# A change to a kernel

A Trainium2 kernel in raw Bass. Each change is traced through the code before it is run; then its result is given, and at the end why.

## The inputs

From the reference program:

~~~python
D_MODEL = 2048
BATCH = 1
SEQ = 512
DEPTH = 1
DEC_BATCH = 8
DEC_SEQ = 8
PAST_LEN = 512
PAGE_SIZE = 128
H_RET = 8
DK_RET = 128
DV_RET = 256
RET_CHUNK = 128
H_SB = 8
D_SB = 128
SB_BLOCK = 128
SB_BIAS_INIT = -8.0
ROPE_BASE = 10000.0
EPS_RMS = 1e-6
EPS_GN = 1e-5
W_RET_QK = H_RET * DK_RET
W_RET_V = H_RET * DV_RET
W_SB = H_SB * D_SB
SPLITS = (W_RET_QK, W_RET_QK, W_RET_V, W_RET_V, W_SB, W_SB, W_SB, W_SB, D_MODEL, D_MODEL)
IN_COLS = 2 * W_RET_QK + 2 * W_RET_V + 4 * W_SB + 2 * D_MODEL
kernel_name = 'retention_stickbreaking_gated_hybrid_step'
_drawn_inputs = setup_inputs
def setup_inputs(seed: int = 0) -> dict:
    key = jax.random.key(seed)
    ks = jax.random.split(key, 14)
    n_pages = PAST_LEN // PAGE_SIZE
    n_used = DEC_BATCH * n_pages
    n_pool = n_used + n_used // 4
    f32 = jnp.float32
    x_prompt = jax.random.normal(ks[0], (BATCH, SEQ, D_MODEL), f32)
    x_sample = jax.random.normal(ks[1], (DEC_BATCH, DEC_SEQ, D_MODEL), f32)
    state_ret = 0.5 * jax.random.normal(ks[2], (DEPTH, DEC_BATCH, H_RET, DK_RET, DV_RET), f32)
    cache_sb_k = jax.random.normal(ks[3], (DEPTH, n_pool, PAGE_SIZE, H_SB, D_SB), f32)
    cache_sb_v = jax.random.normal(ks[4], (DEPTH, n_pool, PAGE_SIZE, H_SB, D_SB), f32)
    page_table = jax.random.permutation(ks[5], n_pool)[:n_used].reshape(DEC_BATCH, n_pages).astype(jnp.int32)
    norm_gain = 1.0 + 0.01 * jax.random.normal(ks[6], (DEPTH, D_MODEL), f32)
    w_in = jax.random.normal(ks[7], (DEPTH, D_MODEL, IN_COLS), f32) * D_MODEL ** -0.5
    sb_bias = SB_BIAS_INIT + 0.1 * jax.random.normal(ks[13], (DEPTH, H_SB), f32)
    ret_gn_gain = 1.0 + 0.01 * jax.random.normal(ks[8], (DEPTH, W_RET_V), f32)
    w_ret_proj = jax.random.normal(ks[9], (DEPTH, W_RET_V, D_MODEL), f32) * W_RET_V ** -0.5
    w_sb_proj = jax.random.normal(ks[10], (DEPTH, W_SB, D_MODEL), f32) * W_SB ** -0.5
    w_out = jax.random.normal(ks[11], (DEPTH, D_MODEL, D_MODEL), f32) * D_MODEL ** -0.5
    final_norm_gain = 1.0 + 0.01 * jax.random.normal(ks[12], (D_MODEL,), f32)
    return {'x_prompt': x_prompt, 'x_sample': x_sample, 'state_ret': state_ret,
            'cache_sb_k': cache_sb_k, 'cache_sb_v': cache_sb_v, 'page_table': page_table,
            'norm_gain': norm_gain, 'w_in': w_in, 'sb_bias': sb_bias, 'ret_gn_gain': ret_gn_gain,
            'w_ret_proj': w_ret_proj, 'w_sb_proj': w_sb_proj, 'w_out': w_out,
            'final_norm_gain': final_norm_gain}
def setup_inputs(seed=0):
    import zlib
    import numpy as np
    out = dict(_drawn_inputs(seed))
    spreads = {}
    factors = {'cache_sb_k': 8.0,
     'cache_sb_v': 8.0,
     'norm_gain': 3.785,
     'sb_bias': 8.0,
     'ret_gn_gain': 8.0,
     'w_sb_proj': 8.0,
     'final_norm_gain': 5.807}
    for name, (base, spread) in spreads.items():
        noise = np.random.default_rng([zlib.crc32(name.encode()), seed]).standard_normal(out[name].shape)
        drawn = base * np.exp(spread * noise) if base else spread * noise
        out[name] = __import__('jax').numpy.asarray(drawn.astype(out[name].dtype))
    for name, factor in factors.items():
        out[name] = (out[name] * factor).astype(out[name].dtype)
    return out
~~~

## The kernel

This version passes the check below. Parts that the changes do not touch are left out, as marked.

~~~python
from contextlib import ExitStack
import numpy as np
import concourse.bass as bass
from concourse import mybir
F32 = mybir.dt.float32
F32R = mybir.dt.float32r
I32 = mybir.dt.int32
ALU = mybir.AluOpType
ACT = mybir.ActivationFunctionType
P = 128
D_MODEL = 2048
SEQ = 512
NB, TS = 8, 8
NS = NB * TS
T = SEQ + NS
# ... lines 16 to 21 left out
QK = 4
# ... lines 23 to 30 left out
ZS0, ZN0, ZW = 1280, 1536, 1600
# ... lines 32 to 49 left out
PER_C = per(4, dve0=1, dve1=1, mg_in0=48, mg_in1=48, mg_used=2, t_ready=2, rh_done=2, merged=2, t_made=4)
class Tally:
    def __init__(self, eng, sems):
        self.eng, self.sems, self.n, self.loop = eng, sems, {}, None
    def value(self, name):
# ... lines 55 to 57 left out
        i, first, each, _ = self.loop
        return i * each.get(name, 0) + (n - first * each.get(name, 0))
    def take(self, name, k=1):
        self.n[name] = self.n.get(name, 0) + k
        self.eng.wait_ge(self.sems[name], self.value(name))
# ... lines 63 to 77 left out
    def enter(self, i, first, each):
        self.loop = (i, first, each, dict(self.n))
    def leave(self, turns):
        _, _, each, before = self.loop
        for name, n in self.n.items():
            one = n - before.get(name, 0)
            assert one == (each.get(name, 0) if one else 0), (name, one, each.get(name, 0))
            self.n[name] = before.get(name, 0) + one * turns
        self.loop = None
def build(nc, x_prompt, x_sample, state_ret, cache_k, cache_v, page_table, norm_gain, w_in, sb_bias, gn_gain,
# ... lines 88 to 90 left out
    with ctx:
# ... lines 92 to 95 left out
        S = {n: ctx.enter_context(nc.semaphore(n)) for n in names}
# ... lines 97 to 104 left out
        XH, _ = sb("XH", [P, KT, T], F32R)
        XL, _ = sb("XL", [P, KT, T], F32R)
        t_at = top[0]
        TH, tl_at = sb("TH", [P, 3, 8, HALF], F32R)
        TL, _ = sb("TL", [P, 3, 8, HALF], F32R)
        raw_at = top[0]
        RAW, _ = sb("RAW", [P, 5, 8, P])
        HI, _ = sb("HI", [P, 3, 8, P], F32R)
        LO, _ = sb("LO", [P, 3, 8, P], F32R)
        IDENT, _ = sb("IDENT", [P, P])
        SBB, _ = sb("SBB", [P, H])
        BIAS, _ = sb("BIAS", [P, 1])
        PT, _ = sb("PT", [1, NB * PAGES], I32)
        SSQ, _ = sb("SSQ", [P, 8])
        RSTD, _ = sb("RSTD", [P, 8])
        ws = top[0]
        XN, _ = sb("XN", [P, 5, D_MODEL], at=t_at)
        JUNK, _ = sb("JUNK", [P, D_MODEL], at=raw_at + 2 * 4096)
        QK_, at = sb("QK_", [P, 2, T], at=ws)
        VG, at = sb("VG", [P, 2, T], at=at)
        KN, _ = sb("KN", [P, 5, P], at=at)
        GS_T, _ = sb("GS_T", [P, 2, T], at=at)
        LH, at = sb("LH", [P, ZS0], F32R, at=at)
        NGB, _ = sb("NGB", [P, D_MODEL], at=at)
        RLR, _ = sb("RLR", [P, 8, T], at=at)
        RLB, _ = sb("RLB", [P, 8, T], F32R, at=at)
        KV, at = sb("KV", [P, NB, 4 * P], at=at)
        UO, _ = sb("UO", [P, 2, P], at=at)
        OV, _ = sb("OV", [P, 2, P], at=at)
        ZQ, at = sb("ZQ", [P, 4 * P], at=at)
        RHB, _ = sb("RHB", [P, 8, T], F32R, at=at)
        T1R, _ = sb("T1R", [P, 8, HALF], at=at)
        NGR, _ = sb("NGR", [1, D_MODEL], at=at)
        ZZ, at = sb("ZZ", [P, ZW + 24], at=at)
        LO_, _ = sb("LO_", [P, ZS0], F32R, at=at)
        LL, at = sb("LL", [P, ZW], at=at)
        VN, at = sb("VN", [P, 5, P], at=at)
        QS, at = sb("QS", [P, NS + 24], at=at)
        MATSR, at = sb("MATSR", [P, 2, P], F32R, at=at)
        GG, at = sb("GG", [P, T], at=at)
        KEEP, at = sb("KEEP", [P, 2, NS], at=at)
# ... lines 146 to 148 left out
        TLR, _ = sb("TLR", [P, 3, 8, HALF], at=tl_at)
# ... lines 150 to 154 left out
        RTT, _ = sb("RTT", [P, 2, T], at=at)
# ... lines 156 to 159 left out
        RVT, _ = sb("RVT", [P, 2, T], at=at)
# ... lines 161 to 165 left out
        KD, _ = sb("KD", [P, 4, P], at=at + 1024)
        KS, _ = sb("KS", [NS, P], at=at)
        KSB, _ = sb("KSB", [P, 2, P], F32R, at=at + 4096)
# ... lines 169 to 194 left out
        GT, _ = sb("GT", [P, 2, T], at=t_at + 50688)
# ... lines 196 to 199 left out
        Z = [ctx.enter_context(nc.psum_tensor(f"Z{s}", [P, 512], F32)) for s in range(4)]
        def acc(s):
            return ACC[s][:, :, 0:HALF]
        def one(ap):
            return ap.rearrange("p (o n) -> p o n", o=1)
# ... lines 205 to 210 left out
        def x_part(kh, th, low=False):
# ... lines 212 to 219 left out
        def _(sp):
            t = Tally(sp, S)
            rot = [0]
            def weights(w, col, half):
                s = rot[0] % 2
                rot[0] += 1
                t.room(f"raw_free{s}")
                src = w[half * 1024:(half + 1) * 1024, bass.ds(col, P)].rearrange("(k p) n -> p k n", p=P)
                sp.dma_start(RAW[:, s], src).then_inc(S[f"raw_in{s}"], 16)
# ... lines 229 to 238 left out
            sp.dma_start(KEEP[:, :, :].rearrange("p a n -> p (a n)"), c_mats[:, 3, :]).then_inc(S["vecs"], 16)
            sp.dma_start(SBB[:], sb_bias[0:1, :].broadcast_to([P, H])).then_inc(S["vecs"], 16)
# ... lines 241 to 275 left out
            def pair(w, c1, c2):
                upper_blocks(w, c1, c2)
                lower_blocks(w, c1, c2)
# ... lines 279 to 285 left out
            def gates_out(dst, c, buf, s):
                t.take("sig_made")
                sp.dma_start(dst[c:c + 2].rearrange("c p n -> p c n"), buf[:, :, :]).then_inc(S[f"g_out{s}"], 16)
# ... lines 289 to 357 left out
            with sp.Fori(1, 4) as i:
# ... lines 359 to 362 left out
                t.leave(3)
# ... lines 364 to 395 left out
            for k in range(4, 8):
                pair(w_in[0], C_GS + 2 * k * P, C_GS + (2 * k + 1) * P)
# ... lines 398 to 407 left out
            pair(w_in[0], C_RQ, C_RK)
            gates_out(d_gs, 12, RQK, 0)
            pair(w_in[0], C_RV, C_RV + P)
            gates_out(d_gs, 14, RG, 1)
            pair(w_in[0], C_RG, C_RG + P)
            def head_loads(h, a):
                pair(w_in[0], C_RQ + h * P, C_RK + h * P)
# ... lines 415 to 419 left out
                pair(w_in[0], C_RV + h * DV, C_RV + h * DV + P)
                states_early(h - 1)
                pair(w_in[0], C_RG + h * DV, C_RG + h * DV + P)
# ... lines 423 to 430 left out
            with sp.Fori(2, H) as i:
                t.enter(i, 2, PER_RET)
                head_loads(i, i - 1)
                t.leave(H - 2)
            a = H - 1
            for k in range(8):
                pair(w_in[0], C_GR + 2 * k * P, C_GR + (2 * k + 1) * P)
# ... lines 438 to 455 left out
                    gates_out(d_gr, 2 * (k - 2), (RQK, RCS, RQK, RG, RQK, RG)[k - 2], k % 2)
                if k == 2:
                    states_late(a)
            t.past("lo_made", 5)
            weights(w_ret[0], 0, 0)
            t.past("lo_made", 6)
            weights(w_ret[0], 0, 1)
            t.skip("lo_made", 7)
            gates_out(d_gr, 12, RQK, 0)
# ... lines 465 to 488 stand in the diff
            block_of(w_out[0], P, 0, 3, "a21_in")
            couple(6)
            block_of(w_out[0], P, 1, 4, "a22_early")
            couple(7)
            def residual(c):
                cols = slice(c * P, (c + 1) * P)
                sp.dma_start(HH[:, 0:4, cols], x_prompt[0, :, cols].rearrange("(n p) d -> p n d", p=P))\
                    .then_inc(S[f"h_in{c % 4}"], 16)
                sp.dma_start(HH[0:NS, 4, cols], x_sample.rearrange("b t n -> (b t) n")[:, cols])\
# ... lines 498 to 502 left out
            def final_weight(k):
                if k >= 2:
                    sp.wait_ge(S["weighed"], k - 1)
                src = final_gain[2 * k * P:2 * (k + 1) * P].rearrange("(o n) -> o n", o=1).broadcast_to([P, 2 * P])
                sp.dma_start(F2[:, k % 2, :], src).then_inc(S[f"fg_in{k % 2}"], 16)
            for k in range(1, 8):
                upper_blocks(w_out[0], 2 * k * P, (2 * k + 1) * P)
                if k == 1:
                    sp.wait_ge(S["lows_made"], 23)
                    sp.wait_ge(S["mg_used"], KT)
# ... lines 513 to 535 left out
        def _(pe):
            t = Tally(pe, S)
            slot, group, unsaid = [0], [0], [None]
            def quarter(xh, xl, k0, first, last, to):
                s, a = slot[0] % 4, group[0] % 2
                slot[0] += 1
                if first:
                    t.room(f"acc_read{a}")
                t.take(f"w_full{s}")
                for k in range(QK):
                    for w, x in ((HI, xh), (HI, xl), (LO, xh)):
                        for half in range(2):
                            mm = pe.matmul(ACC[a][:, half, 0:HALF], w[:, s // 2, s % 2 * QK + k, :],
                                           x[:, k0 + k, half * HALF:(half + 1) * HALF],
                                           start=first and k == 0 and w is HI and x is xh,
# ... lines 551 to 605 left out
            OPER = [(x_part(0, 0), x_part(0, 0, True)), (TH[:, 0], TL[:, 0]), (TH[:, 1], TL[:, 1]),
# ... lines 607 to 636 left out
            def pair(after, oper=OPER, hook=None):
                for n in range(7):
                    product(n, oper, hook)
                    after(n)
                t.skip("hi_made", 7)
                t.skip("lo_made", 7)
                t.skip("comb", 7)
                t.skip("p1_copied")
# ... lines 645 to 666 left out
            def suffix(j, col, later):
                n = BLK[j][1]
                for jj in (j, *later):
                    oo, m = BLK[jj]
                    for part in (LH, LO_):
                        mm = pe.matmul(Z[2][:, col + n - m:col + n], MATSR[:, 0 if jj == j else 1, :],
                                       part[:, oo:oo + m], start=jj == j and part is LH,
                                       stop=jj == (j, *later)[-1] and part is LO_)
                return mm
            def sb_attention(q):
# ... lines 677 to 706 left out
                if q == 4:
                    t.skip("l_ready", 3)
                    t.take("lh_done", 3)
# ... lines 710 to 722 left out
                if q == 7:
                    group_back()
                if q == 9:
                    t.take("a_ready", 3)
                    t.take("vn", 2)
                    t.room("z_read2")
                    for j, (o, n) in enumerate(BLK):
                        mm = pe.matmul(Z[2][:, SEQ - n:SEQ], VN[:, j, :], ZZ[:, o:o + n], start=j == 0, stop=j == 3)
                    mm.then_inc(S["z_dve2"], 1)
                if q == 9:
# ... lines 733 to 750 stand in the diff
                    t.room("z_read3")
                    for g in range(2):
                        for c in range(PAGES + 1):
                            for j in range(4):
                                b = 4 * g + j
                                if c == 0:
                                    t.take(f"v_in{b}", 64)
                                a0 = (ZS0 + c * NS if c < PAGES else ZN0) + b * TS
                                mm = pe.matmul(Z[3][32 * j:32 * j + 32, g * P:(g + 1) * P], ZZ[:, a0:a0 + 32],
# ... lines 760 to 776 left out
            def sb_head(first, new):
                for u in range(2):
                    def after(n):
                        if first and u == 0 and n in (0, 2):
                            pe.wait_ge(S["lows_made"], 3 + n // 2)
                        if first and u == 0 and n == 1:
# ... lines 783 to 787 left out
                    pair(after)
            def nothing(n):
# ... lines 790 to 798 left out
            with pe.Fori(2, H) as i:
                t.enter(i, 2, PER_SB)
                sb_head(False, True)
                t.leave(H - 2)
            sb_head(False, False)
            pair(nothing)
# ... lines 805 to 812 left out
            with pe.Fori(1, 4) as i:
                t.enter(i, 1, PER_PSB)
                for p in range(4):
                    unit(RHB, RLB, 0, "act", units=1)
                t.leave(3)
# ... lines 818 to 913 left out
            def head(attend):
                for u in range(3):
                    def after(n):
# ... lines 917 to 969 left out
            for p in range(1, 7):
                def after(n):
# ... lines 972 to 1015 left out
        def _(act):
            t = Tally(act, S)
            splits = [0]
            def split():
# ... lines 1020 to 1025 left out
                act.activation(HI[:, s // 2, s % 2 * QK:(s % 2 + 1) * QK, :], RAW[:, r, (n % 2) * QK:(n % 2 + 1) * QK, :],
                               ACT.Copy).then_inc(S[f"hi_full{s}"], 1)
            act.preload_act_table_set("natural_log_exp_and_others")
            for n in range(6):
# ... lines 1030 to 1039 left out
                if n == 0:
                    act.wait_ge(S["consts"], 32)
                    act.activation(MATSR[:, :, :], UO[:, :, :], ACT.Copy).then_inc(S["mats_r"], 1)
# ... lines 1043 to 1055 left out
            def hi(n, first=False, pos=None):
# ... lines 1057 to 1065 left out
                if first and n in (1, 2):
# ... lines 1067 to 1070 left out
                act.activation(HI[:, SLOT[pos]], RAW[:, SRC[n]], ACT.Copy).then_inc(S["hi_made"], 1)
            def pair(dst, ready, after, first=False, made=0):
                for n in range(7):
                    if n >= made:
                        hi(n, first)
                    if n == 3:
                        ready()
                        t.past("prod", 1)
                        act.activation(dst[:, 0, 0:HALF], BANK[0], ACT.Copy).then_inc(S["p1_copied"], 1)
                    after(n)
                t.skip("prod", 7)
                t.skip("sum_made", 4)
                t.skip("comb", 7)
# ... lines 1084 to 1098 left out
            def evacuate(s, dst):
                t.take(f"acc_act{s}")
                act.activation(two(dst), acc(s), ACT.Copy).then_inc(S["h0_ev"], 1)
                act.drain().then_inc(S[f"acc_read{s}"], 1)
            def softplus(lo, hi_, parts):
                act.activation(LL[:, lo:hi_], ZZ[:, lo:hi_], ACT.Abs)
                act.drain()
                act.activation(LL[:, lo:hi_], LL[:, lo:hi_], ACT.Exp, scale=-1.0)
                act.drain()
                act.activation(LL[:, lo:hi_], LL[:, lo:hi_], ACT.Ln, bias=1.0).then_inc(S["w_ln"], parts)
            def even_keys(b):
                t.take("z_act0")
                act.activation(KV[:, b, :], Z[0][:, :], ACT.Copy).then_inc(S["z_read0"], 1)
            def query_logits(copy):
                t.take("z_act3")
                act.activation(ZQ[:, :], Z[3][:, :], ACT.Copy).then_inc(S["zq_ready"], 1)
                act.drain().then_inc(S["z_read3"], 1)
            def logits_back(g):
                t.take("z_act3")
                act.activation(ZZ[:, ZS0:ZN0].rearrange("p (c b t) -> p c b t", c=PAGES, b=NB)
# ... lines 1119 to 1122 left out
            def weights_of(j):
                o, n = SEG[j]
                t.take("x_ready")
                act.activation(ZZ[:, o:o + n], ZZ[:, o:o + n], ACT.Exp).then_inc(S["a_ready"], 1)
            def sb_attention(n, a):
                if n == 2:
                    act.activation(BIAS[:, 0:1], SBB[:, bass.ds(a, 1)], ACT.Copy)
                    act.drain()
                    for g, (o, m) in enumerate(SEG):
                        t.take(f"z_act{g}")
                        act.activation(ZZ[:, o:o + m], Z[g][:, 0:m], ACT.Identity, scale=SCALE, bias=BIAS[:, 0:1])
                        act.drain().then_inc(S[f"z_read{g}"], 1)
                    t.take("z_act3")
                    act.activation(ZZ[0:NS, ZN0:ZW], Z[3][0:NS, 0:NS], ACT.Identity, scale=SCALE,
                                   bias=BIAS[0:NS, 0:1])
                    act.activation(QS[:, 0:NS], QK_[:, 0, SEQ:T], ACT.Copy).then_inc(S["qs"], 1)
                    act.drain().then_inc(S["z_read3"], 1)
                if n == 3:
                    softplus(0, ZS0, 3)
                    even_keys(0)
                if n == 4:
                    even_keys(2)
                    t.take("k_out", 32)
                    for o, m in SEG:
                        t.take("l_ready")
                        act.activation(LH[:, o:o + m], LL[:, o:o + m], ACT.Copy).then_inc(S["lh_done"], 1)
# ... lines 1149 to 1156 left out
                    act.activation(GG[:, :], GG[:, :], ACT.Ln, bias=1.0).then_inc(S["ln_made"], 1)
                if n == 6:
                    even_keys(4)
                    logits_back(0)
                if n == 7:
                    even_keys(6)
                    weights_of(0)
                if n == 8:
                    query_logits(1)
                    weights_of(1)
# ... lines 1167 to 1176 stand in the diff
                    act.activation(ZZ[0:NS, ZN0:ZW], ZZ[0:NS, ZN0:ZW], ACT.Exp).then_inc(S["a_ready"], 1)
            def new_keys():
                t.take("z_act0")
                act.activation(KN[:, 0:4, :], Z[0][:, :].rearrange("p (n d) -> p n d", n=4), ACT.Copy)\
                    .then_inc(S["kn"], 1)
                act.drain().then_inc(S["z_read0"], 1)
            def x_high(to, raw, k):
                act.wait_ge(S["t_raw"], k)
# ... lines 1185 to 1193 stand in the diff
                        sb_attention(7 * u + n, a)
                        if new and 7 * u + n == 10:
# ... lines 1196 to 1202 stand in the diff
                if q == 7:
                    x_high(TH[:, 1], TLR[:, 1], 2)
                    evacuate(1, QK_[:, 1, :])
                if q == 8:
                    x_high(TH[:, 0], TLR[:, 0], 3)
                if q == 10:
                    x_high(TH[:, 2], TLR[:, 2], 4)
                    new_keys()
                if q == 11:
                    evacuate(0, VG[:, 0, :])
# ... lines 1213 to 1224 left out
            with act.Fori(2, H) as i:
                t.enter(i, 2, PER_SB)
                sb_head(i - 1, True)
                t.leave(H - 2)
# ... lines 1229 to 1231 left out
            def branch_high(k):
                act.activation(RHB[:, k:k + 2, :], RLR[:, k:k + 2, :], ACT.Copy).then_inc(S["rh_done"], 1)
# ... lines 1234 to 1240 left out
            pair(QK_, first_out, beside_third)
# ... lines 1242 to 1250 left out
            for k in range(16):
# ... lines 1252 to 1263 left out
                act.activation(two(MO[:, s, :]), acc(s), ACT.Copy).then_inc(S["m_ready"], 1)
                act.drain().then_inc(S[f"acc_read{s}"], 1)
            def rstd(lo, hi_):
# ... lines 1267 to 1270 left out
                act.activation(NM5[:, lo:hi_], MV[:, lo:hi_, 0], ACT.Copy, scale=-1.0)
                act.drain()
                for c in range(lo, hi_):
                    act.activation(NM5[:, c:c + 1], NM5[:, c:c + 1], ACT.Copy, scale=RS5[:, c:c + 1])
# ... lines 1275 to 1281 left out
            def keys_by_sample(j):
                for k in range(2):
                    m = T_KS + 2 * j + k
                    ins = act.activation(KMB[:, :, j % 2, k, :], KSB[:, :, :].bitcast(F32), ACT.Copy,
                                         scale=TAB[:, m:m + 1])
                ins.then_inc(S["km"], 1)
# ... lines 1288 to 1302 left out
            def ret_new(n):
                if n == 8:
                    t.past("comb", 0)
                    t.settle()
                    for a, b in ((0, 64), (64, 0)):
                        ins = act.activation(RTT[b:b + 64, :, :], RQK[a:a + 64, :, :], ACT.Copy)
                    ins.then_inc(S["swapped"], 1)
                if n == 17:
                    for g, z in ((0, 2), (1, 1)):
                        t.take(f"z_act{z}")
                        act.activation(RVN[:, 0:4, g * P:(g + 1) * P], Z[z][:, :].rearrange("p (n d) -> p n d", n=4),
                                       ACT.Copy).then_inc(S["rvn"], 1)
# ... lines 1315 to 1326 left out
            def head(a):
                for u, dst in enumerate((RQK, RVT, RG)):
# ... lines 1329 to 1337 left out
                    def after(n):
# ... lines 1339 to 1348 left out
            for k in range(3, 8):
# ... lines 1350 to 1356 left out
                def after(n):
# ... lines 1358 to 1365 left out
            for u in range(8):
# ... lines 1367 to 1375 left out
                def after(n):
# ... lines 1377 to 1383 left out
            def r_high(k):
                act.activation(XH[:, k:k + 2, :], RRAW[:, k:k + 2, :], ACT.Copy).then_inc(S["rh_done"], 1)
# ... lines 1386 to 1415 left out
            def late_high(c0):
                t.take("t_ready")
                act.activation(MQH[:, 1:3, bass.ds(c0, 1), :].rearrange("p a k n -> p a (k n)"), two(MGI[:, 1, 0, :]),
                               ACT.Copy).then_inc(S["rh_done"], 1)
            def t_high(j, lo_, hi_, raws):
                act.wait_ge(S["t_made"], raws)
                act.activation(TTH[:, j, lo_:hi_, :], TRAW[:, j, lo_:hi_, :], ACT.Copy).then_inc(S["rh_done"], 1)
# ... lines 1423 to 1453 left out
            def scaled(n):
                act.activation(HH[:, n, :], HH[:, n, :], ACT.Copy, scale=RSTD[:, n:n + 1]).then_inc(S["y_act"], 1)
            for p in range(7):
                def after(n):
# ... lines 1458 to 1460 left out
                def ready():
                    if p == 0:
                        act.wait_ge(S["mg_used"], KT)
                pair((YA, YB)[p % 2], ready, after, p == 0, 4 if p == 0 else 0)
            for pos, n in enumerate(LAST):
                hi(n, False, pos)
                if pos == 2:
                    t.past("prod", 1)
                    act.activation(YB[:, 0, 0:HALF], BANK[0], ACT.Copy).then_inc(S["p1_copied"], 1)
# ... lines 1470 to 1483 left out
        def _(dve):
            t = Tally(dve, S)
            splits = [0]
            def split():
# ... lines 1488 to 1491 left out
                part = slice(s % 2 * QK, (s % 2 + 1) * QK)
                dve.tensor_tensor(LO[:, s // 2, part, :], RAW[:, r, (n % 2) * QK:(n % 2 + 1) * QK, :],
                                  HI[:, s // 2, part, :].bitcast(F32), ALU.subtract).then_inc(S[f"w_full{s}"], 1)
                if n % 2:
                    dve.drain().then_inc(S[f"raw_free{r}"], 1)
            def scale_rows(n):
                rows = P if n < 4 else NS
                dve.wait_ge(S["rs0"], n + 1)
                dve.scalar_tensor_tensor(XN[0:rows, n, :], XN[0:rows, n, :], RSTD[0:rows, n:n + 1], NGB[0:rows, :],
                                         ALU.mult, ALU.mult).then_inc(S["xs_ready"], 1)
            def scale_half(a):
                dve.wait_ge(S["rs0"], 1)
                part = slice(a * 1024, (a + 1) * 1024)
                dve.scalar_tensor_tensor(XN[:, 0, part], XN[:, 0, part], RSTD[:, 0:1], NGB[:, part],
                                         ALU.mult, ALU.mult).then_inc(S["xs_ready"], 1)
# ... lines 1507 to 1514 left out
            for n in range(5):
# ... lines 1516 to 1518 left out
                for g in range(4):
                    dve.wait_ge(S["xh_done"], 4 * n + g + 1)
                    xc = slice(n * P, n * P + rows)
                    dve.tensor_tensor(XL[:, 4 * g:4 * g + 4, xc],
                                      Z[g][:, :].rearrange("p (k n) -> p k n", k=4)[:, :, 0:rows],
                                      XH[:, 4 * g:4 * g + 4, xc].bitcast(F32), ALU.subtract).then_inc(S["xl_done"], 1)
# ... lines 1525 to 1534 left out
            def finish(dst):
                t.past("prod", -1)
                dve.tensor_tensor(dst[:, 1, 0:HALF], dst[:, 1, 0:HALF], BANK[2], ALU.add).then_inc(S["comb"], 1)
                t.past("prod", 0)
                dve.tensor_tensor(dst[:, 0, HALF:T], dst[:, 0, HALF:T], BANK[3], ALU.add).then_inc(S["comb"], 1)
                dve.drain()
            def sums(early=False):
# ... lines 1542 to 1550 left out
                dve.tensor_tensor(RAW[:, 4], RAW[:, 4 if early else 0], RAW[:, 3], ALU.subtract)
                dve.drain().then_inc(S["sum_made"], 1)
                dve.tensor_tensor(RAW[:, 2], RAW[:, 4], RAW[:, 2], ALU.add).then_inc(S["sum_made"], 1)
            def pair(dst, last, after, made=0):
                if made == 0:
                    lo(0)
                    sums()
                if last is not None:
                    finish(last)
                after(0)
                if made < 3:
                    lo(1)
                after(1)
                if made < 3:
                    lo(2)
                t.take("a12_in", 16)
                dve.tensor_tensor(RAW[:, 4], RAW[:, 1], RAW[:, 4], ALU.subtract).then_inc(S["sum_made"], 1)
                after(2)
                if made < 4:
                    lo(3)
                t.take("p1_copied")
                t.past("prod", 2)
                dve.tensor_tensor(dst[:, 0, HALF:T], dst[:, 0, 0:HALF], BANK[1], ALU.add).then_inc(S["comb"], 1)
                dve.drain()
                after(3)
                lo(4)
                t.past("prod", 3)
                dve.tensor_tensor(dst[:, 1, 0:HALF], dst[:, 0, HALF:T], BANK[2], ALU.add).then_inc(S["comb"], 1)
                dve.drain()
                after(4)
                lo(5)
                t.past("prod", 4)
                dve.tensor_tensor(dst[:, 1, HALF:T], dst[:, 1, 0:HALF], BANK[3], ALU.add).then_inc(S["comb"], 1)
                dve.tensor_tensor(dst[:, 0, HALF:T], dst[:, 0, HALF:T], BANK[3], ALU.add).then_inc(S["comb"], 1)
                after(5)
                lo(6)
                t.past("prod", 5)
                dve.tensor_tensor(dst[:, 0, 0:HALF], dst[:, 0, 0:HALF], BANK[0], ALU.add).then_inc(S["comb"], 1)
                after(6)
                t.skip("hi_made", 7)
                t.skip("prod", 7)
            def argument(to, temp, x):
                t.take("ln_made")
                dve.scalar_tensor_tensor(to[:, :, :], x[:, :, :], 0.0, temp[:, :, :], ALU.min, ALU.subtract)\
# ... lines 1595 to 1599 left out
            def rebuild(to, kh, th):
                dve.tensor_tensor(to, x_part(kh, th).bitcast(F32), x_part(kh, th, True).bitcast(F32), ALU.add)
                dve.drain()
            def x_difference(to, a, b):
                dve.tensor_tensor(to, a, b, ALU.subtract)
                dve.drain().then_inc(S["t_raw"], 1)
            def x_low(to, raw, high):
                t.take("rh_done")
                dve.tensor_tensor(to, raw, high.bitcast(F32), ALU.subtract).then_inc(S["lows_made"], 1)
# ... lines 1609 to 1611 left out
            def log_keep(lo, hi):
                t.take("w_ln")
                dve.scalar_tensor_tensor(LL[:, lo:hi], ZZ[:, lo:hi], 0.0, LL[:, lo:hi], ALU.max, ALU.add)\
                    .then_inc(S["l_raw"], 1)
            def low(dst, src, hi):
                t.take("rh_done")
                dve.tensor_tensor(dst, src, hi.bitcast(F32), ALU.subtract)
            def less_later(j):
                o, n = SEG[j]
                t.take("z_dve2")
                dve.tensor_tensor(ZZ[:, o:o + n], ZZ[:, o:o + n], Z[2][:, 0:n], ALU.subtract).then_inc(S["x_raw"], 1)
# ... lines 1623 to 1635 left out
            def sb_attention(n):
# ... lines 1637 to 1643 left out
                    odd_keys(5)
                    less_later(0)
                if n == 6:
                    odd_keys(7)
                    less_later(1)
                if n == 7:
                    t.take("ln_made")
                    dve.scalar_tensor_tensor(GG[:, :], VG[:, 1, :], 0.0, GG[:, :], ALU.min, ALU.subtract)\
                        .then_inc(S["gate_raw"], 1)
                if n == 8:
# ... lines 1654 to 1674 stand in the diff
                    t.take("z_dve2")
                    dve.tensor_tensor(GG[:, 0:SEQ], Z[2][:, :], GG[:, 0:SEQ], ALU.mult)
                    dve.drain().then_inc(S["z_read2"], 1)
                if n == 12:
                    t.take("z_dve3")
                    dve.tensor_copy(OV[:, :, :], Z[3][:, 0:256].rearrange("p (g d) -> p g d", g=2))\
                        .then_inc(S["o_ev"], 1)
                    dve.drain().then_inc(S["z_read3"], 1)
                if n == 13:
                    t.take("z_dve3")
                    by_sample = "p (b t) -> p b t"
                    dve.tensor_tensor(GG[:, SEQ:T].rearrange(by_sample, b=NB),
                                      Z[3][:, 0:256].rearrange("p (b s) -> p b s", b=NB)[:, :, 0:TS],
                                      GG[:, SEQ:T].rearrange(by_sample, b=NB), ALU.mult).then_inc(S["br"], 1)
                    dve.drain().then_inc(S["z_read3"], 1)
            def sb_head(new, first=False):
                for u, dst in enumerate((QK_, VG)):
                    def after(n):
# ... lines 1693 to 1697 left out
                    pair(dst, None if first and u == 0 else (VG, QK_)[u], after, 1 if first and u == 0 else 0)
# ... lines 1699 to 1730 left out
            dve.memset(ZZ[:, ZN0:ZW + 24], 0.0).then_inc(S["zz_set"], 1)
            dve.drain()
            sb_head(True, True)
            with dve.Fori(2, H) as i:
                t.enter(i, 2, PER_SB)
                sb_head(True)
                t.leave(H - 2)
            sb_head(False)
            def branch_low(k):
                t.take("rh_done")
                dve.tensor_tensor(RLB[:, k:k + 2, :], RLR[:, k:k + 2, :], RHB[:, k:k + 2, :].bitcast(F32), ALU.subtract)\
# ... lines 1742 to 1747 left out
            pair(QK_, VG, beside_third)
# ... lines 1749 to 1762 left out
            def silu_parts(n):
                if n == 4:
                    argument(RT, RT, RG)
                if n == 6:
                    t.take("gain_in", 16)
                    t.take("sig_made")
                    for g in range(2):
                        dve.scalar_tensor_tensor(RG[:, g, :], RG[:, g, :], GN2[:, g:g + 1], RT[:, g, :], ALU.mult, ALU.mult)
                    dve.drain().then_inc(S["gain_used"], 1)
            def prompt_states():
# ... lines 1773 to 1775 left out
                dve.scalar_tensor_tensor(SP_[:, 1, :], SP_[:, 0, :], TAB[:, T_GC:T_GC + 1], Z[1][:, DV:2 * DV],
                                         ALU.mult, ALU.add)
# ... lines 1778 to 1782 left out
                dve.scalar_tensor_tensor(SP_[:, 3, :], SP_[:, 2, :], TAB[:, T_GC:T_GC + 1], Z[2][:, DV:2 * DV],
                                         ALU.mult, ALU.add).then_inc(S["s_ready"], 1)
                dve.drain().then_inc(S["z_read2"], 1)
            def normalise(lo_, hi_, zb):
# ... lines 1787 to 1789 left out
                for c in range(lo_, hi_):
                    ins = dve.bn_aggr(MV[:, c, :], STAT[:, c, :])
                ins.then_inc(S["stat"], 1)
# ... lines 1793 to 1805 left out
            def gated_samples():
                t.take("z_dve3")
                for g in range(2):
# ... lines 1809 to 1812 left out
                    ins = dve.tensor_tensor(RT[:, g, SEQ:T].rearrange(pairs, k=2, t=TS), by_token,
                                            RG[:, g, SEQ:T].rearrange(pairs, k=2, t=TS), ALU.mult)
                ins.then_inc(S["r_ready"], 1)
# ... lines 1816 to 1841 left out
            def rotary(part):
# ... lines 1843 to 1848 left out
                if part == 2:
                    dve.tensor_tensor(RQK[:, :, :], RQK[:, :, :], RTT[:, :, :], ALU.add).then_inc(S["rot"], 1)
# ... lines 1851 to 1878 left out
            def head(a):
                for u, dst in enumerate((RQK, RVT, RG)):
                    def after(n):
# ... lines 1882 to 1889 left out
            for k in range(3, 8):
                def after(n):
# ... lines 1892 to 1900 left out
            for u in range(8):
                def after(n):
# ... lines 1903 to 1936 left out
            def operand(j, i):
                if j == 2:
                    ins = dve.tensor_tensor(raw(2, i), quarter_of(0, 1), quarter_of(0, 0), ALU.subtract)
                if j == 0:
                    ins = dve.tensor_tensor(raw(0, i), quarter_of(1, 1), raw(2, i), ALU.subtract)
                if j == 1:
                    ins = dve.tensor_tensor(raw(1, i), quarter_of(1, 1), quarter_of(0, 1), ALU.subtract)
                if j == 3:
                    ins = dve.tensor_tensor(raw(3, i), quarter_of(1, 0), raw(0, i), ALU.subtract)
                ins.then_inc(S["t_made"], 1)
                dve.drain()
            def early_low(i):
                t.take("rh_done")
                dve.tensor_tensor(MQL[:, 0, bass.ds(i, 1), :], quarter_of(0, 0), MQH[:, 0, bass.ds(i, 1), :].bitcast(F32),
                                  ALU.subtract).then_inc(S["merged"], 1)
            def late_low(i):
                t.take("rh_done")
                dve.tensor_tensor(MQL[:, 1:3, bass.ds(i, 1), :].rearrange("p a k n -> p a (k n)"), two(MGI[:, 1, 0, :]),
                                  MQH[:, 1:3, bass.ds(i, 1), :].rearrange("p a k n -> p a (k n)").bitcast(F32),
                                  ALU.subtract).then_inc(S["merged"], 1)
                dve.drain().then_inc(S["mg_used"], 2)
# ... lines 1958 to 1978 left out
            def t_low(j, lo_, hi_):
                t.take("rh_done")
                dve.tensor_tensor(TTL[:, j, lo_:hi_, :], TRAW[:, j, lo_:hi_, :], TTH[:, j, lo_:hi_, :].bitcast(F32),
                                  ALU.subtract).then_inc(S["lows_made"], 1)
# ... lines 1983 to 2007 left out
            def add(c, s):
# ... lines 2009 to 2015 left out
                dve.tensor_tensor(cols, cols, Z[2 + s][0:NS, 0:P], ALU.add).then_inc(S["h_sum"], 1)
                dve.drain().then_inc(S[f"z_read{2 + s}"], 1)
            def weigh(k, lo_, hi_):
# ... lines 2019 to 2023 left out
                ins = dve.tensor_tensor(cols, cols, one(F2[:, k % 2, :]).broadcast_to([P, m - lo_, 2 * P]), ALU.mult)
                if hi_ == 5:
                    cols = HH[0:NS, 4, 2 * k * P:2 * (k + 1) * P]
                    ins = dve.tensor_tensor(cols, cols, F2[0:NS, k % 2, :], ALU.mult)
                ins.then_inc(S["weighed"], 1)
            dve.memset(SQ[:, :, :], 0.0)
            dve.drain()
            for p in range(7):
                def after(n):
# ... lines 2033 to 2052 left out
            def last_sum(to, a, b, done):
                t.past("prod", done)
                dve.tensor_tensor(to, a, b, ALU.add).then_inc(S["comb"], 1)
# ... lines 2056 to 2063 left out
            dve.tensor_tensor(RAW[:, 4], RAW[:, 1], RAW[:, 4], ALU.subtract).then_inc(S["sum_made"], 1)
# ... lines 2065 to 2102 left out
        def _(pool):
# ... lines 2104 to 2108 left out
            def mask(buf, fill, raw, ready, g):
                t.take(raw)
                t.settle()
                for o in ((0,), (512,), (896, 1152))[g]:
                    ins = causal(buf, o, fill)
                ins.then_inc(S[ready], 1)
# ... lines 2115 to 2204 left out
~~~

## The check

Each version is built for the chip and then run in the instruction-level simulator with its race detector on. The run must end, and the outputs must be finite and agree with the reference within bounds. A version can fail by a data race, a semaphore race, a deadlock, NaN or inf, wrong values, a read of memory that it has not written, or a refusal by the build. The simulator fills memory that was never written with NaN and refuses most reads of bytes that still belong to an earlier tile.

## Change 1, to the kernel above

~~~diff
--- before.py
+++ after.py
@@ -465,24 +465,31 @@
             def merge_in(c, s):
                 for k, src in enumerate((d_gr, d_gs, d_m)):
                     sp.dma_start(MGI[:, s, k, :], src[c]).then_inc(S[f"mg_in{s}"], 16)
+            def merges(i):
+                for k in range(2):
+                    t.take("mg_used")
+                    merge_in(i + 8 * k, k)
             weights(w_ret[0], 8 * P, 0)
             sp.wait_ge(S["g_out0"], 16 * 8)
             merge_in(0, 0)
             weights(w_ret[0], 8 * P, 1)
+            weights(w_ret[0], P, 0)
             gates_out(d_gr, 14, RG, 1)
             sp.wait_ge(S["g_out1"], 16 * 8)
             merge_in(8, 1)
+            weights(w_ret[0], P, 1)
+            weights(w_ret[0], 9 * P, 0)
+            weights(w_ret[0], 9 * P, 1)
+            merges(1)
             def couple(i):
                 for k in range(2):
                     weights(w_ret[0], (i + 8 * k) * P, 0)
                     weights(w_ret[0], (i + 8 * k) * P, 1)
-                for k in range(2):
-                    t.take("mg_used")
-                    merge_in(i + 8 * k, k)
-            with sp.Fori(1, 4) as i:
-                t.enter(i, 1, PER_C)
+                merges(i)
+            with sp.Fori(2, 4) as i:
+                t.enter(i, 2, PER_C)
                 couple(i)
-                t.leave(3)
+                t.leave(2)
             couple(4)
             block_of(w_out[0], 0, 0, 2, "a11_in")
             couple(5)
@@ -733,18 +740,9 @@
                     t.take("ls_low")
                     t.skip("lh_done")
                     t.room("z_read3")
-                    for low in range(2):
-                        part = LO_[:, low * 320:(low + 1) * 320]
-                        pe.matmul(Z[3][:, 0:256], MATSR[:, 0, :], part[:, 0:256], start=low == 0, stop=False)
-                        for c in (3, 2, 1):
-                            pe.matmul(Z[3][:, 0:c * NS].rearrange("p (o n) -> p o n", o=c), MATSR[:, 1, :],
-                                      one(part[:, c * NS:(c + 1) * NS]).broadcast_to([P, c, NS]), start=False, stop=False)
-                        pe.matmul(Z[3][:, 0:256].rearrange("p (o n) -> p o n", o=4), MATSR[0:NS, 1, :],
-                                  one(part[0:NS, 256:320]).broadcast_to([NS, 4, NS]), start=False, stop=low == 1)
-                    for low in range(2):
-                        part = LO_[:, low * 320:(low + 1) * 320]
-                        mm = pe.matmul(Z[3][0:NS, 256:256 + NS], MATSR[0:NS, 0, 0:NS], part[0:NS, 256:320],
-                                       start=low == 0, stop=low == 1)
+                    for m, part in ((0, 0), (1, 0), (1, 512), (0, 512)):
+                        mm = pe.matmul(Z[3][:, 64 * m:320], MATSR[:, m, :], LO_[:, part + 192 * (1 - m):part + 512 - 256 * m],
+                                       start=m == 0 and part == 0, stop=m == 0 and part == 512)
                     mm.then_inc(S["z_dve3"], 1)
                 if q == 11:
                     t.take("a_ready")
@@ -1167,10 +1165,12 @@
                     t.take("gate_raw")
                     act.activation(GG[:, :], GG[:, :], ACT.Exp).then_inc(S["sig_made"], 1)
                 if n == 9:
-                    weights_of(2)
                     logits_back(1)
                     act.drain()
                     softplus(ZS0, ZW, 1)
+                    weights_of(2)
+                    t.take("s_masked")
+                    act.activation(LO_[:, 0:512], LL[:, 0:512], ACT.Copy).then_inc(S["lh_done"], 1)
                 if n == 11:
                     t.take("s_masked")
                     act.activation(ZZ[:, ZS0:ZN0], ZZ[:, ZS0:ZN0], ACT.Exp)
@@ -1185,9 +1185,6 @@
                 act.activation(to, raw, ACT.Copy).then_inc(S["rh_done"], 1)
             def nothing():
                 pass
-            def sample_high():
-                t.take("s_masked")
-                act.activation(LO_[:, 0:320], LL[:, ZS0:ZW], ACT.Copy).then_inc(S["lh_done"], 1)
             def sb_head(a, new, first=False):
                 for u, dst in enumerate((QK_, VG)):
                     def after(n):
@@ -1196,7 +1193,7 @@
                             new_keys()
                         if not new and u == 1:
                             gate_parts(n, QK_, GS_T, QK_)
-                    pair(dst, (nothing, sample_high)[u], after, first and u == 0, 1 if first and u == 0 else 0)
+                    pair(dst, nothing, after, first and u == 0, 1 if first and u == 0 else 0)
             for q in range(16):
                 if q == 3:
                     evacuate(0, QK_[:, 0, :])
@@ -1654,21 +1651,26 @@
                     less_later(2)
                 if n == 9:
                     t.take("w_ln")
-                    dve.scalar_tensor_tensor(LL[:, ZS0:ZW], ZZ[:, ZS0:ZW], 0.0, LL[:, ZS0:ZW], ALU.max, ALU.add)
+                    dve.scalar_tensor_tensor(LL[:, 256:512], ZZ[:, ZS0:ZN0], 0.0, LL[:, ZS0:ZN0], ALU.max, ALU.add)
+                    dve.scalar_tensor_tensor(LL[:, 192:256], ZZ[:, ZN0:ZW], 0.0, LL[:, ZN0:ZW], ALU.max, ALU.add)
                     dve.drain()
-                    dve.tensor_tensor(LL[0:NS, ZN0:ZW], LL[0:NS, ZN0:ZW], KEEP[0:NS, 0, :], ALU.mult)\
-                        .then_inc(S["s_masked"], 1)
+                    dve.tensor_tensor(LL[:, 192:256], LL[:, 192:256], KEEP[:, 0, :], ALU.mult)
+                    for c in (2, 1, 0):
+                        dve.drain()
+                        ins = dve.tensor_tensor(LL[:, c * NS:(c + 1) * NS], LL[:, 320 + c * NS:320 + (c + 1) * NS],
+                                                LL[:, (c + 1) * NS:(c + 2) * NS], ALU.add)
+                    ins.then_inc(S["s_masked"], 1)
                     t.take("sig_made")
                     dve.tensor_tensor(GG[:, :], GG[:, :], VG[:, 1, :], ALU.mult)
                     dve.drain()
                     t.skip("lh_done", 3)
                     t.take("lh_done")
-                    dve.tensor_tensor(LO_[:, 320:640], LL[:, ZS0:ZW], LO_[:, 0:320].bitcast(F32), ALU.subtract)\
+                    dve.tensor_tensor(LO_[:, 512:1024], LL[:, 0:512], LO_[:, 0:512].bitcast(F32), ALU.subtract)\
                         .then_inc(S["ls_low"], 1)
                 if n == 10:
                     t.take("z_dve3")
-                    dve.tensor_tensor(ZZ[:, ZS0:ZN0], ZZ[:, ZS0:ZN0], Z[3][:, 0:256], ALU.subtract)
-                    dve.tensor_tensor(ZZ[0:NS, ZN0:ZW], ZZ[0:NS, ZN0:ZW], Z[3][0:NS, 256:256 + NS], ALU.subtract)
+                    dve.tensor_tensor(ZZ[:, ZS0:ZN0], ZZ[:, ZS0:ZN0], Z[3][:, 64:320], ALU.subtract)
+                    dve.tensor_tensor(ZZ[0:NS, ZN0:ZW], ZZ[0:NS, ZN0:ZW], Z[3][0:NS, 0:NS], ALU.subtract)
                     dve.drain().then_inc(S["z_read3"], 1)
                     dve.tensor_tensor(ZZ[0:NS, ZN0:ZW], ZZ[0:NS, ZN0:ZW], KEEP[0:NS, 1, :], ALU.min)\
                         .then_inc(S["s_masked"], 1)
~~~

### Trace

1. The hunks, in order.
 - Sync queue: `merges(i)` is split out of `couple`. The four loads of columns `P` and `9 * P` move ahead into straight code, and the loop becomes `Fori(2, 4)` with `enter(i, 2, PER_C)` and `leave(2)`. It touches RAW slots 0 and 1, `raw_free0/1`, `mg_used`, `mg_in0/1`, `sig_made`, `g_out1`.
 - PE, q 9: twelve matmuls become four into Z[3], columns 0:320. They read MATSR and LO_[:, 0:1024].
 - ACT, n 9: `weights_of(2)` moves behind `softplus`. A new copy LL[:, 0:512] to LO_[:, 0:512] waits on `s_masked` and increments `lh_done`.
 - ACT: `sample_high` is removed, and `pair` gets `nothing` in both units.
 - DVE, n 9: the log terms are built in LL[:, 0:512] with three running sums, KEEP is used on all 128 rows, and the low part goes to LO_[:, 512:1024].
 - DVE, n 10: the read columns of Z[3] are 64:320 and 0:64.

2. Sync queue, order of loads. The old sequence was (0,0), (0,1), (8P,0), (8P,1), then the loop's (P,0), (P,1), (9P,0), (9P,1), (2P,0) and so on. The new one is the same sequence, so `rot` alternates as before and the consumers see the same columns. Only the `merge_in` and `gates_out` transfers move among them. `merge_in(8, 1)` still stands after `sp.wait_ge(S["g_out1"], 16 * 8)`, so d_gr[14:16] is written first.

3. Sync queue, counts. Before the loop `merges(1)` has taken `mg_used` twice. At i=2 the first take makes n=3, and `value` gives 2*2 + (3 - 2*2) = 3. At i=3 it gives 6 + 3 - 4 = 5, which is right after four takes. `leave(2)` adds 2*2 to `before` = 2, so 6, the old total after three trips. The raw slots get four loads per trip, two per slot, in both versions.

4. Can `weights(P, 0)` ahead of `gates_out(d_gr, 14, RG, 1)` close a cycle? It waits for raw slot 1, so for the split of (8P,0). That split goes to the HI slots of `w_free2` and `w_free3`, free once PE has used the first quarters of column 0. `merge_in(0, 0)` is already issued, so the first merge has its data. Whether an ACT or DVE wait on `g_out1` or `mg_in1` stands before that split lies in omitted lines. The printed lines show no cycle.

5. DVE sums. `LL[:, 256:512]` gets pages 0 to 3 and `LL[:, 192:256]` the new tokens. c=2: LL[128:192] = LL[448:512] + LL[192:256], page 3 plus new. c=1: LL[64:128] = LL[384:448] + LL[128:192]. c=0: LL[0:64] = LL[320:384] + LL[64:128]. So columns 0, 64, 128, 192 hold what is later than pages 0, 1, 2, 3. A drain stands before each dependent add.

6. PE columns. m=0, part=0: output 0:320, moving LO_[192:512], 320 wide. m=1, part=0: output 64:320, moving LO_[0:256], 256 wide. m=1, part=512: LO_[512:768]. m=0, part=512: LO_[704:1024] to 0:320. Page 0 at output 64:128 meets LO_[0:64], and page 3 at 256:320 meets LO_[192:256]. The first matmul has start and covers all 320 columns; the last has stop. 320 fp32 fit one bank. The DVE reads at n 10 match.

7. Rows 64 to 127 of the new block. Z is written there only on rows 0:NS, and ZZ keeps its memset zero, so softplus gives ln 2 on the other rows. They vanish only if `KEEP[64:128, 0, :]` is zero. KEEP comes from `c_mats[:, 3, :]`, all 128 rows written; its contents are left out. Undecided.

8. Who owns the bytes of LL[:, 0:512] and LO_[:, 0:512]? The allocation reads `LO_, _ = sb("LO_", [P, ZS0], F32R, at=at)` and then `LL, at = sb("LL", [P, ZW], at=at)`. The first discards its end, so both start at the same byte: LO_[:, i] is LL[:, i] for i below 1280. The old sample code read LL[:, 1280:1600] and wrote LO_[:, 0:640], which do not meet. The new code reads and writes columns 0:512 of both.

9. Following the values: `act.activation(LO_[:, 0:512], LL[:, 0:512], ACT.Copy)` copies in place and leaves the F32R-rounded high part where the full fp32 value stood. DVE then takes `lh_done` and computes `LL[:, 0:512]` minus `LO_[:, 0:512].bitcast(F32)`: each element minus itself. LO_[:, 512:1024] is exactly zero. The two matmuls with part=512 add nothing, and the suffix sums rest on rounded logs alone. The order is fully fixed by `s_masked` and `lh_done`, so this happens on every schedule and every head.

10. Could the overlap be a race with the prompt part, which reads LO_ in `suffix`? DVE at n 8 runs `less_later(2)`, which takes the fourth `z_dve2`, before it writes LL at n 9. The ACT copy follows `s_masked`, which follows that. The next head's softplus into LL comes after ACT's second `s_masked`, which follows `z_dve3`. No race, and all bytes are written.

11. ACT at n 9 now waits for DVE at n 9. DVE before that point needs `hi` up to index 2 of unit 1, which ACT has issued, and `w_ln` from the softplus just ahead. `weights_of(2)` needs only `x_ready` from `less_later(2)` and the mask. PE at q 9 then gets its third `a_ready`. `s_masked` keeps two increments and two ACT takes per head, and `lh_done` its fourth. No cycle shows.

12. Size of the loss. The log weight is the logit minus a sum of softplus values. With cached keys scaled by 8 and q by the gain 3.785, logits spread by about 30 around a bias near -64, so a positive one can reach tens. If the sum includes the key's own term, as stick-breaking weights need, a term of 30 rounded to a short mantissa shifts the exponent by some thousandths, a relative error of that size in a dominant weight. Cached values and `w_sb_proj` are also scaled by 8, so this branch weighs heavily in the sample output. The kernel carries high and low parts everywhere, which speaks for a tight bound. The Trainium skill does not say how many mantissa bits F32R keeps, and the bound is not printed.

13. Ranking. Certain on every schedule: the low half of the sample logs is zero because LO_ and LL share bytes. Possible: KEEP's lower rows. Both give finite values that are off; no hang, race or illegal operand was found. The forecast is wrong values, with the check's tolerance as the remaining doubt.

Verdict before the run: it gives wrong values (chance of passing: 21 in 100).

### Result

The version read memory that it had not written, or went out of bounds.

~~~text
RuntimeError: Attempt to read data for sbuf tensor LL_81 (id: 38) accessed memory that's potentially conflicting with
  - LO__80 (line 103, 
~~~

## Trying a fix

Steps 8 and 9 found it: the message's `LL_81` and `LO__80` are the tiles sharing a start byte, and the low part reads `LL[:, 0:512]` after the high copy took those bytes. The message is cut after line 103. The sums can go to columns clear of `LO_[:, 0:1024]`.

~~~diff
--- before.py
+++ after.py
@@ -1171,5 +1171,5 @@
                     weights_of(2)
                     t.take("s_masked")
-                    act.activation(LO_[:, 0:512], LL[:, 0:512], ACT.Copy).then_inc(S["lh_done"], 1)
+                    act.activation(LO_[:, 0:512], LL[:, 1024:1536], ACT.Copy).then_inc(S["lh_done"], 1)
                 if n == 11:
                     t.take("s_masked")
@@ -1652,12 +1652,13 @@
                 if n == 9:
                     t.take("w_ln")
-                    dve.scalar_tensor_tensor(LL[:, 256:512], ZZ[:, ZS0:ZN0], 0.0, LL[:, ZS0:ZN0], ALU.max, ALU.add)
-                    dve.scalar_tensor_tensor(LL[:, 192:256], ZZ[:, ZN0:ZW], 0.0, LL[:, ZN0:ZW], ALU.max, ALU.add)
+                    dve.scalar_tensor_tensor(LL[:, ZS0:ZN0], ZZ[:, ZS0:ZN0], 0.0, LL[:, ZS0:ZN0], ALU.max, ALU.add)
+                    dve.scalar_tensor_tensor(LL[:, 1216:1280], ZZ[:, ZN0:ZW], 0.0, LL[:, ZN0:ZW], ALU.max, ALU.add)
                     dve.drain()
-                    dve.tensor_tensor(LL[:, 192:256], LL[:, 192:256], KEEP[:, 0, :], ALU.mult)
+                    dve.tensor_tensor(LL[:, 1216:1280], LL[:, 1216:1280], KEEP[:, 0, :], ALU.mult)
                     for c in (2, 1, 0):
                         dve.drain()
-                        ins = dve.tensor_tensor(LL[:, c * NS:(c + 1) * NS], LL[:, 320 + c * NS:320 + (c + 1) * NS],
-                                                LL[:, (c + 1) * NS:(c + 2) * NS], ALU.add)
+                        ins = dve.tensor_tensor(LL[:, 1024 + c * NS:1024 + (c + 1) * NS],
+                                                LL[:, 1344 + c * NS:1344 + (c + 1) * NS],
+                                                LL[:, 1024 + (c + 1) * NS:1024 + (c + 2) * NS], ALU.add)
                     ins.then_inc(S["s_masked"], 1)
                     t.take("sig_made")
@@ -1666,5 +1667,5 @@
                     t.skip("lh_done", 3)
                     t.take("lh_done")
-                    dve.tensor_tensor(LO_[:, 512:1024], LL[:, 0:512], LO_[:, 0:512].bitcast(F32), ALU.subtract)\
+                    dve.tensor_tensor(LO_[:, 512:1024], LL[:, 1024:1536], LO_[:, 0:512].bitcast(F32), ALU.subtract)\
                         .then_inc(S["ls_low"], 1)
                 if n == 10:
~~~

The sums move to `LL[:, 1024:1536]`, clear of `LO_[:, 0:1024]`; the pages stay in place at 1280:1536, and the fp32 logs survive the high copy. The fourth `z_dve2` still precedes the writes to 1024:1280, and no semaphore count changes. What remains is `KEEP[64:128, 0, :]`, whose contents are not printed and must be zero, and the sync queue's new order of loads. Both are more likely sound than not. Chance of passing: 77 in 100.

The patched version passed the check.

By the code, the high copy and the subtraction now read columns of `LL` that neither of them overwrites, and the run shows that the outputs agree with the reference within bounds; the patched version was not run on a chip. The patch cures the fault: the fp32 logs outlive the copy, and no wait is added. It gives up no part of the change. The doubt of step 7 and of the forecast about `KEEP[64:128, 0, :]`, whose contents are left out, caused no failure here, and the patch keeps that multiplication. The new order of loads was not run alone.

## Why change 1 failed

The rule that decides is the check's: most reads of bytes that still belong to another tensor are refused. The printed part of the message names the two tensors and no instruction; that the refused read is the subtraction's follows from the code, where the earlier reads of `LL` at n 9 all find bytes last written as `LL`. Without that refusal, by the code, the low part becomes each element minus itself, so the correction for F32R rounding is lost. Whether that exceeds the bound was not run. Before the change, `LL[:, ZS0:ZW]`, columns 1280:1600, did not meet the sample parts in `LO_[:, 0:640]`.

The trace in hindsight. Step 10 closes with "No race, and all bytes are written." The run does not contradict those words, but the step stopped short: it asked about order and about written bytes, and did not set the shared bytes that step 8 had found against the check, which refuses most reads of bytes belonging to an earlier tile. Such a refusal stops the run, so no outputs are compared. Step 13 therefore ranked wrong values first and counted no refused read. Its "Both give finite values that are off" was false here, and the verdict named the wrong kind of failure.

Step 12's size estimate bore on the forecast of wrong values and not on the result: the read is refused whatever the size of the loss. The counts in step 3 (3, 5, then 6) and the columns in step 6 hold on a recount.

To carry over. When a change moves data onto bytes that two tensors share, check that no later instruction reads through one name bytes that were last written through the other. Ask who owns the bytes at each read as well as whether they were written.
